# A change to a kernel

A Trainium2 kernel in raw Bass. Each change is traced through the code before it is run; then its result is given, and at the end why.

## The inputs

From the reference program:

~~~python
D_MODEL = 1024
BATCH = 1
SEQ = 512
DEPTH = 2
N_MIXERS = 2
N_POOL_LAYERS = (DEPTH + N_MIXERS - 1) // N_MIXERS
N_MLA_LAYERS = DEPTH // N_MIXERS
EXPAND = 2
POOL_WIDTH = EXPAND * D_MODEL
POOL_WINDOWS = (2, 4, 8, 16)
N_POOL_GROUPS = len(POOL_WINDOWS)
POOL_GROUP = POOL_WIDTH // N_POOL_GROUPS
N_HEADS = 16
QK_NOPE_DIM = 128
QK_ROPE_DIM = 64
QK_HEAD_DIM = QK_NOPE_DIM + QK_ROPE_DIM
V_HEAD_DIM = 128
Q_LORA_RANK = 384
KV_LORA_RANK = 256
MLA_WIDTH = N_HEADS * V_HEAD_DIM
MLA_IN_WIDTH = Q_LORA_RANK + KV_LORA_RANK + QK_ROPE_DIM + MLA_WIDTH
ROPE_THETA = 10000.0
Q_BLOCK = 128
EPS = 1e-6
DEPTH_2 = 1
CHUNK = 64
SGU_CHUNK = 128
HEAD_DIM = 64
D_ATTN = D_MODEL // 2
N_ATTN_HEADS = D_ATTN // HEAD_DIM
D_SGU = D_MODEL // 2
SGU_GROUP_DIM = 64
N_SGU_GROUPS = D_SGU // SGU_GROUP_DIM
D_MIX = D_ATTN + D_SGU
D_IN = 3 * D_ATTN + N_ATTN_HEADS + 2 * D_SGU
D_FF = -(-8 * D_MODEL // (3 * 256)) * 256
_drawn_inputs = setup_inputs
def setup_inputs(seed=0):
    out = dict(first_inputs(seed))
    for name, value in second_inputs(seed + 1).items():
        if name != "x":
            out[name + "_2"] = value
    return out
def setup_inputs(seed=0):
    import zlib
    import numpy as np
    out = dict(_drawn_inputs(seed))
    spreads = {}
    factors = {'pool_norm': 3.101,
     'pool_scale': 4.881,
     'mla_norm': 8.0,
     'mla_q_norm': 8.0,
     'mla_kv_norm': 8.0,
     'sgu_ln_g_2': 5.489,
     'sgu_ln_b_2': 32.084}
    for name, (base, spread) in spreads.items():
        noise = np.random.default_rng([zlib.crc32(name.encode()), seed]).standard_normal(out[name].shape)
        drawn = base * np.exp(spread * noise) if base else spread * noise
        out[name] = __import__('jax').numpy.asarray(drawn.astype(out[name].dtype))
    for name, factor in factors.items():
        out[name] = (out[name] * factor).astype(out[name].dtype)
    return out
~~~

## The kernel

This version passes the check below. Parts that the changes do not touch are left out, as marked.

~~~python
from contextlib import ExitStack
import numpy as np
import concourse.bass as bass
from concourse import mybir
P = 128
S = 512
NB = S // P
D = 1024
DC = D // P
POOL_W = 2048
WINDOWS = (2, 4, 8, 16)
PAD = max(WINDOWS)
PC = POOL_W // P
# ... lines 14 to 28 left out
SC = D_SGU // P
SGU_HALF = 64
FF = 2816
# ... lines 32 to 38 stand in the diff
RIGHT = ("b11", "t4", "b21", "t2", "b22", "t3", "t1")
ROW_PARTS = (("a11", "a22"), ("a12",), ("s4", "s2"), ("s3", "s1"))
ROWS = len(ROW_PARTS)
# ... lines 42 to 57 left out
COLUMN_SIZES = (("pool_norm", DC), ("pool_scale", PC), ("mla_norm", DC), ("q_norm", QC), ("kv_norm", KC),
# ... lines 59 to 65 left out
TILE = {name: sum(n for _, n in TILE_SIZES[:i]) for i, (name, _) in enumerate(TILE_SIZES)}
N_TILES = sum(n for _, n in TILE_SIZES)
# ... lines 68 to 73 left out
QUARTER = D_SGU // 2
GATED = QUARTER + FOX_HEADS
WIDE = 4 * GATED
WIDE_TILES = (MIXED["z", 0], MIXED["z", 1])
# ... lines 78 to 82 left out
RING = 4
RAW = 2
HALF_D = D // 2
# ... lines 86 to 144 left out
def sweep(engine, n, tail=0, first=0):
    turn_1, turns = max(1, -(-first // RING)), (n - tail) // RING
    done = min(turn_1 * RING, n)
    for unit in range(first, done):
        yield 0, unit
    if turns > turn_1 + 1:
        with engine.Fori(turn_1, turns) as turn:
            for j in range(RING):
                yield turn, j
        done = turns * RING
    for unit in range(done, n):
        yield 0, unit
def starts(turn, j, n):
    return isinstance(turn, int) and j < n
class NormSemaphores:
    def __init__(self, sem, stage, before, chunks, common):
        self.before, self.chunks = before, chunks
        self.mean, self.prepared, self.inv, self.xg_hi, self.xg_lo = common
# ... lines 163 to 165 left out
class HeadSemaphores:
    def __init__(self, sem, kind):
        self.scores = sem(f"{kind}_scores")
        self.peaks = sem(f"{kind}_peaks")
        self.exped = sem(f"{kind}_exped")
        self.transposed = sem(f"{kind}_transposed")
        self.prob_t_hi = sem(f"{kind}_prob_t_hi")
# ... lines 173 to 179 stand in the diff
    X = mybir.AxisListType.X
    ctx = ExitStack()
    with ctx:
# ... lines 183 to 186 left out
        def place(kib, name, shape, dtype=f32):
            with ExitStack() as s:
                if kib:
                    s.enter_context(nc.sbuf_tensor(f"below_{name}", [P, int(kib * 256)], f32))
                return s.enter_context(nc.sbuf_tensor(name, shape, dtype))
        def plain(ap):
            return ap.bitcast(f32)
        raw = sb("raw", [P, RAW, WIDE])
        w_hi = sb("w_hi", [P, RING, WIDE], f32r)
        w_lo = sb("w_lo", [P, RING, WIDE], f32r)
# ... lines 197 to 203 left out
        ones = sb("ones", [P, P])
# ... lines 205 to 217 left out
        branch_sq = sb("branch_sq", [P, NB])
        branch_inv = sb("branch_inv", [P, NB])
        x = place(0, "x", [P, DC, S])
# ... lines 221 to 226 stand in the diff
        pooled = place(112, "pooled", [P, PC, S])
        y_hi = place(48, "y_hi", [P, PC, S], f32r)
        y_lo = place(16, "y_lo", [P, PC, S], f32r)
        out_w_hi, out_w_lo = (place(80 + 8 * i, f"out_w_{i}", [P, 2, D], f32r) for i in range(2))
        out_sums, out_parts = place(96, "out_sums", [P, 2, D]), place(104, "out_parts", [P, 4, S // 2])
# ... lines 232 to 247 left out
        zx = [place(at, f"zx_{i}", [P, n, 2, S], f32r) for i, (at, n) in enumerate(ZX_PARTS)]
# ... lines 249 to 290 left out
        bank = [ctx.enter_context(nc.psum_tensor(f"bank{b}", [P, S], f32)) for b in range(8)]
        MEAN_BANK = 7
        def col(name, k=0):
            at = COLUMNS[name] + k
            return cols[:, at:at + 1]
        tile_loaded = [sem(f"tile_loaded_{i}") for i in range(RAW)]
        tile_hi, tile_lo, tile_used = sem("tile_hi"), sem("tile_lo"), sem("tile_used")
        half_loaded, half_hi, half_lo = sem("half_loaded"), sem("half_hi"), sem("half_lo")
        cols_in, small_in, ln_in = sem("cols_in"), sem("small_in"), sem("ln_in")
        patterns, made = sem("patterns"), sem("made")
        x_loaded = [sem(f"x_loaded_{i}") for i in range(4)]
# ... lines 302 to 342 left out
        attn_hi_done, attn_lo_done = sem("attn_hi_done"), sem("attn_lo_done")
        attn_squared, attn_summed, attn_mean, attn_prepared, attn_inv_done = (sem(n) for n in ("attn_squared", "attn_summed", "attn_mean", "attn_prepared", "attn_inv_done"))
# ... lines 345 to 352 stand in the diff
        out_summed, OUT_SUMMED = angle_ready, 2
        out_cast, OUT_CAST = table_done, 2
# ... lines 355 to 365 left out
        def wait_unit(engine, u):
            if ends_tile(u):
                engine.wait_ge(tile_used, unit_tile(u) + 1)
# ... lines 369 to 387 left out
        def row(p, r):
            s, width = row_slot(p, r), HALF_D * len(ROW_PARTS[r])
            if s < RING:
                return w_hi[:, s, 0:width], w_lo[:, s, 0:width]
            return wx_hi[:, s - RING, 0:width], wx_lo[:, s - RING, 0:width]
        def pair_raw(p):
            return raw_x if (p - FRONT) % 2 else raw
        def row_raw(p, r):
            return pair_raw(p)[:, int(r > 0), 0:HALF_D * len(ROW_PARTS[r])] if r < ROWS - 1 else s31_sum[:]
        def wait_loaded(engine, p):
            n, odd = divmod(p - FRONT, 2)
            for i in range(RAW):
                if odd:
                    engine.wait_ge(odd_loaded[i], 16 * (n + 2))
                else:
                    engine.wait_ge(tile_loaded[i], 16 * (RAW_BEFORE[i] + n + 1))
# ... lines 404 to 408 left out
            return right_hi[:, i], right_lo[:, i]
        def both(ap):
# ... lines 411 to 427 stand in the diff
                    if isinstance(turn, int) and j in WIDE_TILES:
                        sp.dma_start(raw[:, j % RAW, :], stream_wide[j - WIDE_TILES[0]]).then_inc(tile_loaded[j % RAW], 16)
                    else:
                        sp.dma_start(raw[:, j % RAW, 0:D], stream[turn * RING + j]).then_inc(tile_loaded[j % RAW], 16)
            def rope_rows(g, part, halves):
                if part == 0:
                    sp.wait_ge(turned_hi_done, 2 * g + 2)
                else:
                    sp.wait_ge(turned_lo_done, 2 * g + 2)
                for i in halves:
                    source, at = (turned_hi, turned_lo)[part], HALF * (2 * part + i)
                    for h in range(GH):
                        sp.dma_start(plain(rope_q[at:at + HALF, g % 2, h, :]),
                                     plain(source[HALF * h:HALF * h + HALF, i, :])).then_inc(rope_q_in, 16)
            def reload(i):
                first, n = ZX_AT.index((i, 0)), ZX_PARTS[i][1]
                sp.dma_start(plain(zx[i][:]), xg_spill[:, first:first + n, :, :]).then_inc(zx_back, 16)
            def out_loads(stage):
                for j in range(7, PC - 1):
                    kind, i = OUT_TILES[stage][j - RAW]
# ... lines 448 to 454 stand in the diff
                load(turn, j)
            for i in range(5 * GROUPS + 1):
# ... lines 457 to 462 left out
            sp.wait_ge(mla.scores, 3 * 12)
            sp.wait_ge(zx_spilled, 32)
            sp.wait_ge(rope_q_in, 256 * GROUPS)
# ... lines 466 to 468 left out
            sp.wait_ge(tile_used, group_tile(GROUPS - 1, GH) + 1)
            reload(3)
            def stack_head(h):
                pair, rows, slot = h // 2, slice(FOX_D * (h % 2), FOX_D * (h % 2 + 1)), plain(stacked[:, h % 2])
                sp.wait_ge(qk_lo, 2 * pair + 2)
                if h == 0:
                    sp.wait_ge(c_ready, 1)
                    sp.wait_ge(stacked_ones, 1)
                if h >= 2:
                    sp.wait_ge(fox.scores, 3 * (h - 1))
                for at, which, source in ((0, 0, fq_hi), (FOX_D, 0, fq_lo), (0, 1, fq_hi), (0, 2, fk_hi), (FOX_D, 2, fk_hi),
                                          (0, 3, fk_lo)):
                    sp.dma_start(slot[at:at + FOX_D, which, :], plain(source[rows, pair, :])).then_inc(head_stacked[h % 2], 16)
                for at, which, part in ((FOX_D, 1, 0), (FOX_D + 2, 3, 2)):
                    sp.dma_start(slot[at:at + 2, which, :], plain(c_parts[h:h + 1, part:part + 2, :])).then_inc(head_stacked[h % 2], 16)
# ... lines 484 to 493 left out
            sp.wait_ge(fox.scores, 3 * FOX_HEADS)
            sp.dma_start(x[:], spill).then_inc(x_back, 16)
            for turn, j in sweep(sp, FIRST_ROW, first=TILE["mix"] + 26):
                load(turn, j)
            for p in range(FRONT, FC):
                if p == FRONT:
                    sp.wait_ge(tile_lo, FIRST_ROW)
                elif p > FRONT + 1:
                    sp.wait_ge(tile_lo, row_count(p - 2, 2))
                for i in range(RAW):
                    landed = odd_loaded[i] if (p - FRONT) % 2 else tile_loaded[i]
                    sp.dma_start(pair_raw(p)[:, :, HALF_D * i:HALF_D * (i + 1)],
                                 stream[TILE["ffn_up"] + 2 * p + i].rearrange("p (a b) -> p a b", a=2)).then_inc(landed, 16)
            for d in range(FC):
                sp.wait_ge(tile_lo, row_count(FC - 1 - (FC - 1 - FRONT) % 2, 2) if d < RAW else DOWN_ROW + d - RAW + 1)
                sp.dma_start(raw[:, d % RAW, 0:D], stream[TILE["ffn_down"] + d]).then_inc(tile_loaded[d % RAW], 16)
            for i in (*range(2 * NB - 2), 2 * NB - 1):
                store(sp, i)
            sp.wait_ge(stored, 16 * 2 * NB)
        @block.gpsimd
        def _(pool):
# ... lines 515 to 524 left out
            def low_tiles(n, first=0):
                for turn, j in sweep(pool, n, first=first):
                    pool.wait_ge(tile_hi, turn * RING + (j + 1))
                    width = WIDE if isinstance(turn, int) and j in WIDE_TILES else D
                    pool.tensor_tensor(w_lo[:, j % RING, 0:width], raw[:, j % RAW, 0:width], plain(w_hi[:, j % RING, 0:width]),
                                       ALU.subtract).then_inc(tile_lo, 1)
            def turn_rows(g):
                pool.wait_ge(unit_evac, evacuated(("rope", g, 0)))
                pool.wait_ge(rope_copied, g)
                for i, (t, table, op) in enumerate(((turned_1, sin, ALU.subtract), (turned_2, cos, ALU.add))):
                    pool.tensor_tensor(rope_t[:], rope_2[:], table[:], ALU.mult).then_inc(turn_steps, 1)
                    pool.wait_ge(turn_steps, 2 * g - 1 + i)
                    pool.tensor_tensor(t[:], t[:], rope_t[:], op).then_inc(turned, 1)
                    pool.wait_ge(turned, 2 * g + i + 1)
# ... lines 539 to 546 stand in the diff
                turn_rows(g)
            low_tiles(TILE["mla_out"] + 1, first=first)
            first = TILE["mla_out"] + 1
            for n, chunks in enumerate((range(0, 4), range(4, 6), range(6, 8), ())):
# ... lines 551 to 553 left out
                for k in chunks:
                    pool.wait_ge(y_hi_done, PC + k + 1)
                    pool.tensor_tensor(y_lo[:, k, :], z[:, k, :], plain(y_hi[:, k, :]), ALU.subtract).then_inc(y_lo_done, 1)
# ... lines 557 to 559 left out
            for b in range(NB):
                pool.wait_ge(zvn_hi_done, b + 1)
                pool.tensor_tensor(zvn_lo[:, b, :], zv[:, b, :], plain(zvn_hi[:, b, :]), ALU.subtract).then_inc(zvn_lo_done, 1)
# ... lines 563 to 565 left out
            pool.wait_ge(tile_lo, DOWN_ROW)
            for d in range(FC):
                pool.wait_ge(tile_hi, DOWN_ROW + d + 1)
                s = DOWN_SLOT[d % RING]
                pool.tensor_tensor(w_lo[:, s, 0:D], raw[:, d % RAW, 0:D], plain(w_hi[:, s, 0:D]),
                                   ALU.subtract).then_inc(tile_lo, 1)
        @block.scalar
        def _(act):
# ... lines 574 to 578 left out
            def split_tile(stage, turn, j):
                t = TILE[stage] + j + AHEAD
                if isinstance(turn, int) and t >= N_TILES:
                    return
                act.wait_ge(tile_loaded[t % RAW], turn * (16 * RING // RAW) + 16 * (t // RAW + 1))
                if not starts(turn, t, RING):
                    act.wait_ge(tile_used, turn * RING + (t - RING + 1))
                width = WIDE if isinstance(turn, int) and t in WIDE_TILES else D
                act.activation(w_hi[:, t % RING, 0:width], raw[:, t % RAW, 0:width], ACT.Copy).then_inc(tile_hi, 1)
            def gained_chunk(n, k, xg, gain):
                act.wait_ge(n.x_ready, k + 1)
                act.activation(xg[:, k, :], x[:, k, :], ACT.Copy, scale=gain(k)).then_inc(n.xg_hi, 1)
# ... lines 591 to 598 left out
            def norm_root(n):
                act.wait_ge(n.prepared, n.before + 1)
                act.activation(inv[:], mean_sq[:], ACT.Sqrt).then_inc(n.inv, 1)
# ... lines 602 to 624 stand in the diff
                    norm_root(norm["pool"])
                elif n > 1:
                    act.wait_ge(pooled_ready, n - 1)
                    act.activation(pooled_hi[:, POOL_ORDER[n - 2], :], pooled[:, POOL_ORDER[n - 2], :], ACT.Copy).then_inc(pooled_hi_done, 1)
            for n in range(PC):
                split_tile("pool_z", 0, n)
                if n == 0:
                    act.wait_ge(pooled_ready, PC - 1)
                    act.activation(pooled_hi[:, POOL_ORDER[PC - 2], :], pooled[:, POOL_ORDER[PC - 2], :], ACT.Copy).then_inc(pooled_hi_done, 1)
# ... lines 634 to 637 left out
                if n == 0:
                    act.wait_ge(pooled_ready, PC)
                    act.dma_start(pos_i[:], positions).then_inc(pos_in, 16)
                    act.activation(pooled_hi[:, POOL_ORDER[PC - 1], :], pooled[:, POOL_ORDER[PC - 1], :], ACT.Copy).then_inc(pooled_hi_done, 1)
# ... lines 642 to 646 left out
            def y_high(k, before=0):
                act.wait_ge(mla.out if before else y_ready, k + 1)
                act.activation(y_hi[:, k, :], z[:, k, :], ACT.Copy).then_inc(y_hi_done, 1)
            def out_stage(stage, n, gained, square, first=0):
                def weight_casts(i):
# ... lines 652 to 654 left out
                    for r in range(2):
                        act.activation(out_w_hi[:, r, :], out_sums[:, r, :], ACT.Copy).then_inc(out_cast, 1)
                def copy_first(i):
# ... lines 658 to 661 left out
                    act.activation(out_parts[:, 0, :], cells(stage, i)[0][:, TOKENS[0]], ACT.Copy, scale=-1.0).then_inc(first_copied, 1)
                split_tile(stage, 0, first)
                done = 4 * (stage == "mla_out")
                for i, t in enumerate(T_ORDER):
                    act.wait_ge(t_summed, T_SUMMED + done + i + 1)
                    act.activation(out_t_hi[:, t], out_t[:, t], ACT.Copy).then_inc(t_cast, 1)
# ... lines 668 to 697 left out
            def unit_high(u):
# ... lines 699 to 704 left out
                act.activation(target[:, j, :], bank[UNIT_BANK[UNIT[u]]][:], ACT.Copy).then_inc(unit_hi, 1)
            def prepare_tile(g, i):
                for n, (kind, k) in enumerate(GROUP_TILES[i]):
                    if kind != "rope":
                        unit_high((kind, g, k))
                    elif by_scalar((kind, g, k)):
# ... lines 711 to 713 left out
                        act.activation(rope_2[:], bank[UNIT_BANK[UNIT[(kind, g, k)]]][:], ACT.Copy).then_inc(rope_copied, 1)
# ... lines 715 to 723 left out
            def turn_split(g):
# ... lines 725 to 727 left out
                for i, t in enumerate((turned_1, turned_2)):
                    act.activation(turned_hi[:, i, :], t[:], ACT.Copy).then_inc(turned_hi_done, 1)
            act.dma_start(spill, x[:]).then_inc(x_spilled, 16)
            for u in range(LC + 1 + ZN):
# ... lines 732 to 736 left out
                if u == 1:
                    act.wait_ge(norm["mla"].xg_lo, norm["mla"].chunks + DC)
                    for i, part in enumerate((mla_xg_hi, mla_xg_lo)):
                        act.dma_start(xg_spill[:, :, i, :], plain(part[:])).then_inc(zx_spilled, 16)
# ... lines 741 to 743 left out
                if u == LC + 1:
# ... lines 745 to 748 left out
                    act.activation(rope_k_hi[:], bank[5][:], ACT.Copy).then_inc(rope_k_hi_done, 1)
                if u == LC + 3:
                    for i in range(LC):
                        act.wait_ge(lat_ready, i + 1)
                        act.activation(lat_hi[:, i, :], lat[:, i, :], ACT.Copy).then_inc(lat_hi_done, 1)
# ... lines 754 to 770 left out
            def normalise_last(h, target, before=0):
                b = NB - 1
                act.wait_ge(sum_inverted, before + h + 1)
                act.activation(target[:, ROW[b]:ROW[b + 1]], target[:, ROW[b]:ROW[b + 1]], ACT.Copy,
                               scale=inv_sum[:, h % 2, b:b + 1]).then_inc(probs, 1)
# ... lines 776 to 815 left out
            def mix_square_chunk(k):
# ... lines 817 to 820 left out
                act.activation(mix_sq[:, k % 2, 1, :] if k else mix_sqsum[:, 1, :], x[:, k, :], ACT.Square,
                               scale=col("final_norm", k)).then_inc(n.squared, 1)
# ... lines 823 to 833 left out
            def sgu_evacuate(c):
                act.wait_ge(tile_used, MIXED["z", 2 * c + 1] + 1)
                half = slice(QUARTER * (c % 2), QUARTER * (c % 2 + 1))
                for b in range(NB):
                    source = bank[2 + b][:, 0:QUARTER] if c == 0 else bank[6 + b // 2][:, QUARTER * (b % 2):QUARTER * (b % 2 + 1)]
                    act.activation((zv, zu)[c // 2][:, b, half], source, ACT.Copy,
                                   scale=inv_t[:, b:b + 1]).then_inc(z_evac, 1)
# ... lines 841 to 1043 left out
            act.activation(y_out[:, NB - 1, 0:HALF_D], y_out[:, NB - 1, 0:HALF_D], ACT.Copy,
                           scale=fin_inv[:, NB - 1:NB]).then_inc(fin_root, 1)
# ... lines 1046 to 1050 left out
        def _(dve):
# ... lines 1052 to 1060 left out
            def sum_chunk(n, k, pairs):
                if k:
                    dve.wait_ge(n.squared, len(pairs) * (k + 1))
                    if k >= 2:
                        dve.wait_ge(n.summed, len(pairs) * (k - 1))
                    for total, square in pairs:
                        dve.tensor_tensor(total, total, square(k), ALU.add).then_inc(n.summed, 1)
# ... lines 1068 to 1074 left out
            def take(stage, m):
                dve.wait_ge(tile_used, TILE[stage] + out_at(stage, "first", m) + 1)
                dve.tensor_tensor(x[:, m, :], out_bank(stage, CHUNK_BANK[stage][m])[:], x[:, m, :], ALU.add).then_inc(bank_taken, 1)
            def right_operands(stage, ready, y_count):
# ... lines 1079 to 1093 left out
                def t_block_low(i):
                    dve.wait_ge(t_cast, T_CAST + done + T_ORDER.index(i) + 1)
                    dve.tensor_tensor(out_t_lo[:, i], out_t[:, i], plain(out_t_hi[:, i]), ALU.subtract).then_inc(t_cut, 1)
                y_block_low(2, 0)
                t_block_low(3)
                dve.tensor_tensor(y_lo[:, 12:16, :], z[:, 12:16, :], plain(y_hi[:, 12:16, :]), ALU.subtract).then_inc(t_cut, 1)
# ... lines 1100 to 1108 left out
            def weight_sums(stage, i):
                p, t = out_pair(stage, i), TILE[stage] + out_at(stage, "direct", i)
                for u in (t, t + 1):
                    dve.wait_ge(tile_loaded[u % RAW], 16 * (u // RAW + 1))
                dve.wait_ge(out_cut, OUT_CUT + 2 * p)
                direct, crossed = raw[:, t % RAW, 0:D], raw[:, (t + 1) % RAW, 0:D]
                dve.tensor_tensor(halves(out_sums[:, 1, :]), halves(direct), both(crossed[:, HALF_D:D]), ALU.add).then_inc(out_summed, 1)
                dve.wait_ge(out_summed, OUT_SUMMED + OUT_SUMS * p + 1)
                dve.tensor_tensor(out_sums[:, 0, HALF_D:D], out_sums[:, 1, HALF_D:D], direct[:, 0:HALF_D], ALU.add).then_inc(out_summed, 1)
                dve.wait_ge(out_summed, OUT_SUMMED + OUT_SUMS * p + 2)
                dve.tensor_tensor(out_sums[:, 0, 0:HALF_D], out_sums[:, 0, HALF_D:D], crossed[:, 0:HALF_D], ALU.add).then_inc(out_summed, 1)
            def residual(stage, n, xg_hi, xg_lo, gain, pairs):
                def take_last(m):
                    dve.wait_ge(tile_used, TILE[stage] + out_at(stage, "second", m) + 1)
                    dve.tensor_tensor(x[:, m, :], out_bank(stage, CHUNK_BANK[stage][m])[:], x[:, m, :], ALU.add).then_inc(n.x_ready, 1)
                def weight_lows(i):
                    p = out_pair(stage, i)
                    for r in range(2):
                        dve.wait_ge(out_cast, OUT_CAST + 2 * p + r + 1)
                        dve.tensor_tensor(out_w_lo[:, r, :], out_sums[:, r, :], plain(out_w_hi[:, r, :]), ALU.subtract).then_inc(out_cut, 1)
# ... lines 1129 to 1191 left out
            def rope_angles(i):
                if i == 0:
                    dve.wait_ge(pos_in, 16)
                    settle(dve.tensor_copy(angle[:], pos_i[:]))
                    settle(dve.tensor_scalar(angle[:], angle[:], col("inv_freq"), None, ALU.mult))
# ... lines 1197 to 1202 left out
                for part in TWO_PI_PARTS[1:]:
                    settle(dve.scalar_tensor_tensor(reduced[:], turns_of[:], -part, reduced[:], ALU.mult, ALU.add))
                if i:
                    settle(dve.tensor_scalar(reduced[:], reduced[:], TWO_PI / 4, None, ALU.add))
                dve.tensor_scalar(reduced[:], reduced[:], 3.1415925, -3.1415925, ALU.min, ALU.max).then_inc(angle_ready, 1)
            dve.memset(ones[:], 1.0).then_inc(made, 1)
# ... lines 1209 to 1227 stand in the diff
                              cols[:, COLUMNS["mix_norm"]:COLUMNS["mix_norm"] + DC], ALU.mult).then_inc(made, 1)
            for i in range(2):
                settle(dve.memset(u_pad[:, i, 0:PAD], 0.0))
            dve.wait_ge(n.inv, n.before + 1)
            def pooled_low(c):
                dve.wait_ge(pooled_hi_done, PC)
                dve.tensor_tensor(pooled_lo[:, c, :], pooled[:, c, :], plain(pooled_hi[:, c, :]),
                                  ALU.subtract).then_inc(pooled_lo_done, 1)
            for c in range(PC):
                window = WINDOWS[POOL_ORDER[c] // PG]
                u = u_pad[:, c % 2, :]
                dve.wait_ge(tile_used, TILE["pool_u"] + c + 1)
# ... lines 1240 to 1253 left out
            for c in range(PC):
                dve.wait_ge(tile_used, TILE["pool_z"] + c + 1)
# ... lines 1256 to 1259 left out
            def y_low(c):
                dve.wait_ge(y_hi_done, c + 1)
                dve.tensor_tensor(y_lo[:, c, :], z[:, c, :], plain(y_hi[:, c, :]), ALU.subtract).then_inc(y_lo_done, 1)
            for c in range(PC):
                if c % 2:
                    dve.wait_ge(tile_used, TILE["pool_group"] + c // 2 + 1)
# ... lines 1266 to 1277 left out
            def unit_low(u):
                kind, g, j = u
                hi, lo = {"k": (k_hi, k_lo), "q": (q_hi, q_lo), "v": (v_hi, v_lo)}[kind]
                dve.wait_ge(unit_hi, hi_units(u))
                dve.tensor_tensor(lo[:, j, :], bank[UNIT_BANK[UNIT[u]]][:], plain(hi[:, j, :]), ALU.subtract).then_inc(unit_evac, 1)
# ... lines 1283 to 1299 left out
            def turned_low(g):
                for i, t in enumerate((turned_1, turned_2)):
                    dve.wait_ge(turned_hi_done, 2 * g + i + 1)
                    dve.tensor_tensor(turned_lo[:, i, :], t[:], plain(turned_hi[:, i, :]), ALU.subtract).then_inc(turned_lo_done, 1)
# ... lines 1304 to 1309 left out
            for u in range(LC + 1 + ZN):
                if u == EARLY:
                    prepare_tile(0, 0)
                dve.wait_ge(tile_used, TILE["mla_in"] + u + 1 + int(u >= EARLY))
# ... lines 1314 to 1339 left out
                if u == LC + 2:
# ... lines 1341 to 1345 left out
                    dve.tensor_tensor(rope_k_lo[:], bank[5][:], plain(rope_k_hi[:]), ALU.subtract).then_inc(rope_k_lo_done, 1)
                if u == LC + 4:
                    for c in range(LC):
                        dve.wait_ge(lat_hi_done, c + 1)
                        dve.tensor_tensor(lat_lo[:, c, :], lat[:, c, :], plain(lat_hi[:, c, :]), ALU.subtract).then_inc(lat_lo_done, 1)
# ... lines 1351 to 1427 left out
            def qk_low(m):
                hi, lo = ((fq_hi, fq_lo), (fk_hi, fk_lo))[m % 2]
# ... lines 1430 to 1600 left out
            def right_low(name, source, done):
                hi, lo = right(name)
# ... lines 1603 to 1606 left out
            def row_low(p, r):
                dve.wait_ge(tile_hi, row_count(p, r))
                hi, lo = row(p, r)
# ... lines 1610 to 1675 left out
            def act_low(d):
                dve.wait_ge(act_hi_done, d + 1)
                dve.tensor_tensor(act_lo[:, d % ACT_RING, :], acts[:, d, :], plain(act_hi[:, d % ACT_RING, :]), ALU.subtract).then_inc(act_lo_done, 1)
# ... lines 1679 to 1714 left out
            for b in range(NB):
                if b:
                    final_block(b - 1)
                if b == NB - 1:
                    dve.wait_ge(fin_squared, 2 * b + 1)
                    dve.tensor_tensor(y_out[:, b, 0:HALF_D], bank[(4 + 2 * b) % 8][:], gain_row[:, 0:HALF_D],
                                      ALU.mult).then_inc(last_gained, 1)
# ... lines 1722 to 1728 left out
        def _(pe):
            def three(target, a_hi, a_lo, b_hi, b_lo, start, stop):
                pe.matmul(target, a_hi, b_hi, start=start, stop=False)
                pe.matmul(target, a_hi, b_lo, start=False, stop=False)
                return pe.matmul(target, a_lo, b_hi, start=False, stop=stop)
            def wblock(t, i, width=P):
                return w_hi[:, t % RING, width * i:width * (i + 1)], w_lo[:, t % RING, width * i:width * (i + 1)]
            def wait_tile(turn, t):
                pe.wait_ge(tile_lo, turn * RING + (t + 1))
            def projection(stage, turn, j, b, xg_hi, xg_lo, first=None):
                t = TILE[stage] + j
                wait_tile(turn, t)
                for k in range(DC):
                    if first is not None:
                        pe.wait_ge(first.xg_lo, first.chunks + k + 1)
                    last = three(b[:], *wblock(t, k), xg_hi[:, k, :], xg_lo[:, k, :], k == 0, k == DC - 1)
                last.then_inc(tile_used, 1)
            def mean(sem_in, value, total, b, sem_out):
                pe.wait_ge(sem_in, value)
                pe.matmul(b[:], ones[:], total, start=True, stop=True).then_inc(sem_out, 1)
            def out_tile(stage, j, part):
# ... lines 1750 to 1758 left out
                if part[-1] == 7:
                    last.then_inc(tile_used, 1)
# ... lines 1761 to 1800 left out
            def out_product(stage, n, first=0):
                taken = BANK_TAKEN + 2 * out_pair(stage, 0)
                for j, (kind, i) in enumerate(OUT_TILES[stage]):
                    if (kind, i) == ("first", 4) and stage == "pool_out":
# ... lines 1805 to 1814 left out
                        elif kind == "second":
                            pe.wait_ge(t_cut, T_CUT + OUT_CUTS * (1 + (stage == "mla_out")))
                        out_tile(stage, j, range(8))
# ... lines 1818 to 1848 stand in the diff
            for i in range(PC * PG // 8):
                t = TILE["pool_group"] + i
# ... lines 1851 to 1853 left out
                for half in range(2):
# ... lines 1855 to 1859 left out
                    for k in range(PG):
                        last = three(bank[c % 4][:], *wblock(t, PG * half + k), pooled_hi[:, PG * group + k, :],
                                     pooled_lo[:, PG * group + k, :], k == 0, k == PG - 1)
                    last.then_inc(tile_used if half else half_tile, 1)
            out_product("pool_out", norm["mla"])
            def unit(u):
# ... lines 1866 to 1877 left out
                if kind == "v":
                    for c in range(KC):
                        hi, lo = wblock(t, c, S)
# ... lines 1881 to 1887 left out
                last.then_inc(tile_used if ends_tile(u) else unit_done, 1)
# ... lines 1889 to 1950 left out
            def late_gate(n):
# ... lines 1952 to 1961 left out
                last.then_inc(tile_used, 1)
# ... lines 1963 to 2171 left out
            def half_product(p, name, b, half):
# ... lines 2173 to 2175 left out
                hi, lo = row(p, r)
# ... lines 2177 to 2220 left out
            for k in range(FC - LAST):
# ... lines 2222 to 2226 left out
                last.then_inc(tile_used, 1)
# ... lines 2228 to 2235 left out
def kernel(x, positions, pool_norm, pool_w_in, pool_w_group, pool_scale, pool_w_out, mla_norm, mla_w_in,
# ... lines 2237 to 2244 left out
        np.asarray(a)[0] for a in (
            x, positions, pool_norm, pool_w_in, pool_w_group, pool_scale, pool_w_out, mla_norm, mla_w_in,
            mla_q_norm, mla_w_q_b, mla_kv_norm, mla_w_kv_b, mla_w_out, mix_norm_g_2, w_in_2, b_f_2, sgu_ln_g_2,
            sgu_ln_b_2, w_s_2, b_s_2, out_norm_g_2, w_out_2, ffn_norm_g_2, w_gate_up_2, w_down_2))
    final_norm, final_norm_2 = np.asarray(final_norm), np.asarray(final_norm_g_2)
    stream = np.zeros((N_TILES, P, 8 * P), np.float32)
# ... lines 2251 to 2296 left out
    stream_wide = np.zeros((len(WIDE_TILES), P, WIDE), np.float32)
    for c in range(4):
        at = gates + FOX_HEADS + (D_SGU if c < 2 else 0) + QUARTER * (c % 2)
        for k in range(DC):
            part = rows(w_in, k)[:, at:at + QUARTER]
            if c == 0:
                stream_wide[k // 4, :, GATED * (k % 4):GATED * (k % 4) + QUARTER] = part
                stream_wide[k // 4, :, GATED * (k % 4) + QUARTER:GATED * (k % 4 + 1)] = rows(w_in, k)[:, gates:gates + FOX_HEADS]
            else:
                put(MIXED["z", 2 * c + k // 4], QUARTER * (k % 4), part)
# ... lines 2307 to 2312 left out
    for n in range(FC):
        outputs(TILE["ffn_up"] + 2 * n, w_gate_up[:, P * n:P * (n + 1)])
        outputs(TILE["ffn_up"] + 2 * n + 1, w_gate_up[:, FF + P * n:FF + P * (n + 1)])
        if n >= FRONT:
            t = stream[TILE["ffn_up"] + 2 * n + 1]
            t[:] = np.concatenate([t[:, HALF_D:], t[:, :HALF_D]], axis=1)
    def as_columns(v):
        return v.reshape(-1, P).T
    inv_freq = (1.0 / (10000.0 ** (np.arange(0, ROPE, 2, dtype=np.float32) / np.float32(ROPE)))).astype(np.float32)
    sign = np.repeat(np.array([-1, 1, -1, 1], np.float32), HALF)
    columns = np.concatenate([as_columns(v) for v in (
        pool_norm, pool_scale, mla_norm, mla_q_norm, mla_kv_norm, final_norm, mix_norm, out_norm, ffn_norm,
# ... lines 2325 to 2330 stand in the diff
        "columns": columns,
        "counts_in": counts,
        "positions_in": np.tile(positions, (P, 1)),
# ... lines 2334 to 2339 stand in the diff
    args = [nc.dram_tensor(k, v.shape, mybir.dt.from_np(v.dtype), kind="ExternalInput").ap() for k, v in arrays.items()]
    spill = nc.dram_tensor("spill", (P, DC, S), mybir.dt.float32, kind="Internal").ap()
    xg_spill = nc.dram_tensor("xg_spill", (P, DC, 2, S), mybir.dt.float32, kind="Internal").ap()
    out = nc.dram_tensor("out", (P, NB, D), mybir.dt.float32, kind="ExternalOutput").ap()
    build(nc, *args, spill, xg_spill, out)
    r = run_bass_kernel_spmd(nc, [arrays], core_ids=[0])
    return r.results[0]["out"].transpose(1, 0, 2).reshape(1, S, D)
~~~

## The check

Each version is built for the chip and then run in the instruction-level simulator with its race detector on. The run must end, and the outputs must be finite and agree with the reference within bounds. A version can fail by a data race, a semaphore race, a deadlock, NaN or inf, wrong values, a read of memory that it has not written, or a refusal by the build. The simulator fills memory that was never written with NaN and refuses most reads of bytes that still belong to an earlier tile.

## Change 1, to the kernel above

~~~diff
--- before.py
+++ after.py
@@ -32,7 +32,7 @@
 FC = FF // P
 EPS = 1e-6
 WARM = 12
-FILL = 6
+OPENING = 3
 POOL_BANKS = 7
 FRONT = 4
 PRODUCTS = ("a11", "a22", "a12", "s2", "s4", "s3", "s1")
@@ -173,7 +173,7 @@
         self.prob_t_lo = sem(f"{kind}_prob_t_lo")
         self.weighted = sem(f"{kind}_weighted")
         self.out = sem(f"{kind}_out")
-def build(nc, x_in, stream, columns, counts_in, positions, rows_in, w_s, stream_wide, spill, xg_spill, out):
+def build(nc, x_in, stream, columns, counts_in, positions, rows_in, w_s, stream_wide, stream_first, spill, xg_spill, out):
     f32, f32r, i32 = mybir.dt.float32, mybir.dt.float32r, mybir.dt.int32
     ACT = mybir.ActivationFunctionType
     ALU = mybir.AluOpType
@@ -221,6 +221,7 @@
         z = place(16, "z", [P, PC, S])
         pool_xg_hi, pool_xg_lo = (place(48 + 16 * i, f"pool_xg_{i}", [P, DC, S], f32r) for i in range(2))
         pooled_hi, pooled_lo = (place(80 + 32 * i, f"pooled_{i}", [P, PC, S], f32r) for i in range(2))
+        raw_first = place(80, "raw_first", [P, DC, OPENING, P])
         pool_sq, pool_sqsum = place(144, "pool_sq", [P, 2, S]), place(148, "pool_sqsum", [P, S])
         u_pad = place(144, "u_pad", [P, 2, PAD + S])
         sum_a, sum_b = place(148.25, "sum_a", [P, PAD + S]), place(150.5, "sum_b", [P, PAD + S])
@@ -345,8 +346,8 @@
         ffn_evac, gate_silu, act_ready, act_hi_done, act_lo_done = (sem(n) for n in ("ffn_evac", "gate_silu", "act_ready", "act_hi_done", "act_lo_done"))
         odd_loaded = x_loaded[:RAW]
         summed, combined = sem("weights_summed"), sem("products_combined")
-        copied, COPIED_BEFORE = half_hi, 1
-        last_gained, GAINED_BEFORE = half_lo, 1
+        copied, COPIED_BEFORE = half_hi, DC - OPENING
+        last_gained, GAINED_BEFORE = half_lo, DC - OPENING
         t_summed, T_SUMMED = pooled_ready, PC
         t_cast, T_CAST = pooled_hi_done, PC
         t_cut, T_CUT = pooled_lo_done, PC
@@ -411,17 +412,22 @@
             return ap.unsqueeze(1).to_broadcast([P, 2, ap.shape[-1]])
         def halves(ap):
             return ap.rearrange("p (a b) -> p a b", a=2)
+        OPENING_PIECES = (0, 1), (1, 2), (2, 4), (4, 8)
+        opening_loaded = half_loaded, tile_loaded[0], tile_loaded[1], tile_loaded[0]
+        def opening_cut(k, early, late):
+            return (early, k + 1) if k < DC - OPENING else (late, k - (DC - OPENING) + 1)
         TOKENS = slice(0, S // 2), slice(S // 2, S)
         CHUNKS = slice(0, DC // 2), slice(DC // 2, DC)
         block = ctx.enter_context(nc.Block())
         @block.sync
         def _(sp):
-            sp.dma_start(raw[:, 0, 0:HALF_D], stream[0, :, 0:HALF_D]).then_inc(half_loaded, 16)
-            for i in range(4):
-                sp.dma_start(x[:, 2 * i:2 * i + 2, :], x_in[:, 2 * i:2 * i + 2, :]).then_inc(x_loaded[i], 16)
-                if i == 0:
-                    sp.dma_start(raw[:, 0, HALF_D:D], stream[0, :, HALF_D:]).then_inc(tile_loaded[0], 16)
-            sp.dma_start(raw[:, 1, 0:D], stream[1]).then_inc(tile_loaded[1], 16)
+            for i, (first, last) in enumerate(OPENING_PIECES):
+                if i == OPENING:
+                    sp.wait_ge(tile_loaded[0], 16)
+                sp.dma_start(raw_first[:, first:last], stream_first[:, first:last]).then_inc(opening_loaded[i], 16)
+                sp.dma_start(x[:, first:last, :], x_in[:, first:last, :]).then_inc(x_loaded[i], 16)
+            sp.wait_ge(tile_loaded[OPENING % RAW], 16)
+            sp.dma_start(raw[:, OPENING % RAW, 0:D], stream[OPENING]).then_inc(tile_loaded[OPENING % RAW], 16)
             def load(turn, j):
                 if not starts(turn, j, RAW):
                     sp.wait_ge(tile_lo, turn * RING + (j - RAW + 1))
@@ -448,7 +454,7 @@
                     if kind in ("direct", "crossed"):
                         sp.wait_ge(out_summed, OUT_SUMMED + OUT_SUMS * (out_pair(stage, i) + 1))
                     load(0, TILE[stage] + j)
-            for turn, j in sweep(sp, TILE["pool_out"] + 7):
+            for turn, j in sweep(sp, TILE["pool_out"] + 7, first=OPENING + 1):
                 load(turn, j)
             out_loads("pool_out")
             for turn, j in sweep(sp, TILE["heads"], first=TILE["pool_out"] + PC - 1):
@@ -539,8 +545,8 @@
                 for i, t in enumerate((turned_1, turned_2)):
                     pool.wait_ge(turned_hi_done, 2 * g + i + 1)
                     pool.tensor_tensor(turned_lo[:, i, :], t[:], plain(turned_hi[:, i, :]), ALU.subtract).then_inc(turned_lo_done, 1)
-            pool.wait_ge(tile_lo, 2)
-            first = 2
+            pool.wait_ge(tile_lo, OPENING)
+            first = OPENING
             for g in range(1, GROUPS):
                 low_tiles(group_tile(g, 0) + AHEAD + 1, first=first)
                 first = group_tile(g, 0) + AHEAD + 1
@@ -602,23 +608,23 @@
             act.dma_start(cols[:], columns).then_inc(cols_in, 16)
             act.dma_start(counts[:], counts_in).then_inc(small_in, 16)
             act.dma_start(b_f[:], rows_in[:, 0:FOX_HEADS]).then_inc(small_in, 16)
-            act.wait_ge(half_loaded, 16)
-            act.activation(w_hi[:, 0, 0:HALF_D], raw[:, 0, 0:HALF_D], ACT.Copy).then_inc(half_hi, 1)
-            act.wait_ge(cols_in, 16)
             n = norm["pool"]
-            for k in range(DC):
-                if k == 2:
-                    act.wait_ge(tile_loaded[0], 16)
-                    act.activation(w_hi[:, 0, HALF_D:D], raw[:, 0, HALF_D:D], ACT.Copy).then_inc(tile_hi, 1)
-                act.wait_ge(x_loaded[k // 2], 16)
-                act.activation(pool_xg_hi[:, k, :], x[:, k, :], ACT.Copy, scale=col("pool_norm", k)).then_inc(n.xg_hi, 1)
-            split_tile("pool_u", 0, -2)
-            for k in range(DC):
+            def opening_square(k):
                 if k >= 3:
                     act.wait_ge(n.summed, k - 2)
                 act.activation(pool_sq[:, k % 2, :] if k else pool_sqsum[:], x[:, k, :], ACT.Square).then_inc(n.squared, 1)
-                if k == 3:
-                    split_tile("pool_u", 0, -1)
+            for k in range(DC):
+                i = next(i for i, (first, last) in enumerate(OPENING_PIECES) if first <= k < last)
+                act.wait_ge(opening_loaded[i], 32 if i == OPENING else 16)
+                act.activation(w_hi[:, 0:OPENING, P * k:P * (k + 1)], raw_first[:, k], ACT.Copy).then_inc(opening_cut(k, half_hi, tile_hi)[0], 1)
+                if k == 0:
+                    act.wait_ge(cols_in, 16)
+                act.wait_ge(x_loaded[i], 16)
+                act.activation(pool_xg_hi[:, k, :], x[:, k, :], ACT.Copy, scale=col("pool_norm", k)).then_inc(n.xg_hi, 1)
+                if k >= 2:
+                    opening_square(k - 2)
+            opening_square(DC - 2)
+            opening_square(DC - 1)
             for n in range(PC):
                 split_tile("pool_u", 0, n)
                 if n == 0:
@@ -1209,19 +1215,20 @@
             dve.wait_ge(patterns, 6)
             for i in range(2):
                 dve.tensor_tensor(fold[:, ROPE * i:ROPE * (i + 1)], ident[:, 0:ROPE], ident[:, ROPE:P], ALU.add).then_inc(made, 1)
-            dve.wait_ge(half_hi, 1)
-            dve.tensor_tensor(w_lo[:, 0, 0:HALF_D], raw[:, 0, 0:HALF_D], plain(w_hi[:, 0, 0:HALF_D]), ALU.subtract).then_inc(half_lo, 1)
-            dve.wait_ge(cols_in, 16)
             n = norm["pool"]
+            pool_pairs = [(pool_sqsum[:], lambda c: pool_sq[:, c % 2, :])]
             for k in range(DC):
-                if k == 2:
-                    dve.wait_ge(tile_hi, 1)
-                    dve.tensor_tensor(w_lo[:, 0, HALF_D:D], raw[:, 0, HALF_D:D], plain(w_hi[:, 0, HALF_D:D]), ALU.subtract).then_inc(tile_lo, 1)
+                dve.wait_ge(*opening_cut(k, half_hi, tile_hi))
+                w = w_lo[:, 0:OPENING, P * k:P * (k + 1)]
+                dve.tensor_tensor(w, raw_first[:, k], plain(w_hi[:, 0:OPENING, P * k:P * (k + 1)]),
+                                  ALU.subtract).then_inc(opening_cut(k, half_lo, tile_lo)[0], 1)
+                if k == 0:
+                    dve.wait_ge(cols_in, 16)
                 low_chunk(n, k, pool_xg_hi, pool_xg_lo, lambda c: col("pool_norm", c))
-            dve.wait_ge(tile_hi, 2)
-            dve.tensor_tensor(w_lo[:, 1, 0:D], raw[:, 1, 0:D], plain(w_hi[:, 1, 0:D]), ALU.subtract).then_inc(tile_lo, 1)
-            for k in range(DC):
-                sum_chunk(n, k, [(pool_sqsum[:], lambda c: pool_sq[:, c % 2, :])])
+                if k >= 3:
+                    sum_chunk(n, k - 3, pool_pairs)
+            for k in range(DC - 3, DC):
+                sum_chunk(n, k, pool_pairs)
             norm_mean(n, bank[MEAN_BANK])
             dve.wait_ge(small_in, 32)
             dve.tensor_tensor(gain12[:], cols[:, COLUMNS["final_norm"]:COLUMNS["final_norm"] + DC],
@@ -1818,31 +1825,30 @@
             pe.wait_ge(made, 1)
             for i in range(WARM):
                 pe.matmul(bank[7][:, 0:P], ones[:], ones[:], start=True, stop=True)
-            def first_tile(n):
+            def first_tiles_by_chunk(n):
+                tiles = range(OPENING)
                 for k in range(DC):
-                    if k == 2:
-                        for i in range(FILL):
-                            pe.matmul(bank[7][:, 0:P], ones[:], ones[:], start=True, stop=True)
-                    if k % 4 == 0:
-                        pe.wait_ge(half_lo if k == 0 else tile_lo, 1)
+                    hi, lo = ([wblock(j, k)[part] for j in tiles] for part in range(2))
                     pe.wait_ge(n.xg_hi, k + 1)
-                    hi, lo = wblock(0, k)
-                    pe.matmul(bank[0][:], hi, pool_xg_hi[:, k, :], start=k == 0, stop=False)
-                    pe.matmul(bank[0][:], lo, pool_xg_hi[:, k, :], start=False, stop=False)
-                for k in range(DC):
+                    for j in tiles:
+                        pe.matmul(bank[j][:], hi[j], pool_xg_hi[:, k, :], start=k == 0, stop=False)
+                    pe.wait_ge(*opening_cut(k, half_lo, tile_lo))
+                    for j in tiles:
+                        pe.matmul(bank[j][:], lo[j], pool_xg_hi[:, k, :], start=False, stop=False)
                     pe.wait_ge(n.xg_lo, k + 1)
-                    last = pe.matmul(bank[0][:], wblock(0, k)[0], pool_xg_lo[:, k, :], start=False, stop=k == DC - 1)
-                last.then_inc(tile_used, 1)
+                    for j in tiles:
+                        last = pe.matmul(bank[j][:], hi[j], pool_xg_lo[:, k, :], start=False, stop=k == DC - 1)
+                        if k == DC - 1:
+                            last.then_inc(tile_used, 1)
             n = norm["pool"]
-            first_tile(n)
-            projection("pool_u", 0, 1, bank[1], pool_xg_hi, pool_xg_lo)
-            wait_tile(0, 2)
+            first_tiles_by_chunk(n)
+            wait_tile(0, OPENING)
             for k in range(DC):
-                if k == DC // 2:
+                if k == 1:
                     mean(n.summed, DC - 1, pool_sqsum[:], bank[MEAN_BANK], n.mean)
-                last = three(bank[2][:], *wblock(2, k), pool_xg_hi[:, k, :], pool_xg_lo[:, k, :], k == 0, k == DC - 1)
+                last = three(bank[OPENING][:], *wblock(OPENING, k), pool_xg_hi[:, k, :], pool_xg_lo[:, k, :], k == 0, k == DC - 1)
             last.then_inc(tile_used, 1)
-            for j in range(3, 2 * PC):
+            for j in range(OPENING + 1, 2 * PC):
                 if j >= POOL_BANKS:
                     pe.wait_ge(in_evac, j - POOL_BANKS + 1)
                 projection("pool_u", 0, j, bank[j % POOL_BANKS], pool_xg_hi, pool_xg_lo)
@@ -2325,6 +2331,7 @@
         b_s, np.tile(inv_freq, GH), sign)], axis=1)
     counts = np.tile((1.0 / np.arange(1, PAD + 1)).astype(np.float32), (P, 1))
     lines = np.tile(np.concatenate([b_f, ln_g, ln_b, final_norm_2]), (P, 1))
+    first = np.stack([stream[TILE["pool_u"] + j].reshape(P, DC, P) for j in range(OPENING)], axis=2)
     arrays = {
         "x_in": x.T.reshape(DC, P, S).transpose(1, 0, 2),
         "stream": stream,
@@ -2334,6 +2341,7 @@
         "lines": lines,
         "w_s": w_s.transpose(2, 0, 1).reshape(P, SGU_G * P),
         "stream_wide": stream_wide,
+        "stream_first": first,
     }
     arrays = {k: np.ascontiguousarray(v) for k, v in arrays.items()}
     nc = bacc.Bacc("TRN2", target_bir_lowering=False, num_devices=1)
~~~

### Trace

1. Hunks in order.
   - `FILL` goes, `OPENING = 3` comes; `build` gains `stream_first`.
   - `raw_first` is placed at 80 KiB.
   - `COPIED_BEFORE` and `GAINED_BEFORE` go from 1 to `DC - OPENING`.
   - New `OPENING_PIECES`, `opening_loaded`, `opening_cut`.
   - SP: four weight pieces and four x pieces, then tile 3 into `raw`; the sweep starts at 4.
   - Pool: low tiles start at 3.
   - ACT: per-chunk casts of tiles 0 to 2, gains and squares interleaved.
   - DVE: the matching lows, with sums interleaved.
   - PE: tiles 0 to 2 by chunk into banks 0 to 2, tile 3 into bank 3, the mean at k == 1.
   - Host: builds `first` and adds it to `arrays`.

2. Host layout. `stream[j].reshape(P, DC, P)` stacked on axis 2 gives (128, 8, 3, 128), the shape of `raw_first`. Keys run x_in, stream, columns, counts, positions, lines, w_s, stream_wide, stream_first, then `spill`; the signature has the same order. Chunk k of tile j is columns 128k to 128k+127, which is what `wblock(j, k)` reads.

3. Space. `raw_first` is 8·3·128·4 = 12288 bytes per partition, 80 to 92 KiB. It lies inside `pooled_hi` (80 to 112), so the top does not grow. `pool_xg` ends at 80 and `pool_sq` starts at 144. Does the first `pooled_hi` write overrun a live read? ACT writes it after `act.wait_ge(pooled_ready, n - 1)`. DVE produces pooled chunks after `dve.wait_ge(tile_used, ...)`, and PE raises `tile_used` only after `half_lo` 5 and `tile_lo` 3, thus after every DVE low; ACT's own casts precede those lows. Ordered. Other tenants at 80 KiB (such as `out_w_hi`) come with the output stage or later.

4. DMA semaphores. Piece 0 raises `half_loaded` to 16, piece 1 `tile_loaded[0]` to 16, piece 2 `tile_loaded[1]` to 16. Piece 3 raises `tile_loaded[0]` to 32. Can two in-flight DMAs mix on one semaphore, which the Trainium skill's DMA page warns of? SP does `wait_ge(tile_loaded[0], 16)` before piece 3 and `wait_ge(tile_loaded[1], 16)` before tile 3, so each count is full first. Final counts are 32 and 32, as with tiles 0 to 3 before. `split_tile` at n = 0 takes t = 3 (the old call with -2 made t = 1, so `AHEAD` is 3) and waits `tile_loaded[1]` for 16·(1+1) = 32: met by tile 3.

5. SP sweep with `first=4`: `turn_1` = 1, `done` = 4, no python units, then Fori from 1. Tile 4 waits `tile_lo` 4+0-1 = 3, which is the end of the opening lows, hence after ACT's wait for 32 on `tile_loaded[0]`. Tile 5 waits `tile_lo` 4, so tile 3 has left raw slot 1. Tile 3 itself goes into `raw[:, 1]`, which nothing used earlier. Closed.

6. ACT and DVE cut counts. `opening_cut`: k = 0..4 raise the half semaphore to 1..5; k = 5, 6, 7 raise `tile_hi`/`tile_lo` to 1, 2, 3. So tile 3 is number 4 in both. Pool waits `tile_lo` 3, then its sweep with first = 3 yields unit 3 and waits `tile_hi` 4. The aliases `copied` and `last_gained` start from 5, matching `half_hi` and `half_lo`.

7. Does the interleaving deadlock? ACT at k squares k-2; DVE at k sums k-3.
   - ACT k = 5 squares 3 and needs `summed` 1, from DVE k = 4. That needs `half_hi` 5, `xg_hi` 5 and `squared` 2, all issued by ACT by k = 4.
   - ACT k = 6 squares 4 and needs `summed` 2, from DVE k = 5, needing `tile_hi` 1, `xg_hi` 6, `squared` 3: all ahead of ACT's block.
   - ACT k = 7 squares 5 and needs 3, from DVE k = 6 with `tile_hi` 2 and `squared` 4.
   - The trailing squares 6 and 7 need 4 and 5, from DVE k = 7 and `sum_chunk(5)`; the latter needs `squared` 6, done at ACT k = 7.
   No cycle. The two `pool_sq` slots: square 3 reuses slot 1 after sum 1. Closure `n` in `opening_square` is still `norm["pool"]` at every call; the rebinding loop comes later.

8. x pieces: chunk k waits `x_loaded[i]` of its own piece, 16 each; squares read chunks already waited for. The later `odd_loaded` counts start from the same 16. `cols_in` is waited for at k == 0 before the first gain on both engines. The body of `low_chunk` is left out; its printed use takes the x chunk after its gain.

9. PE opening. The hi matmuls follow only `pe.wait_ge(n.xg_hi, k + 1)`, while the w_hi chunk has its completion on `half_hi`/`tile_hi`. Can PE read w_hi early? ACT issues the cast of chunk k just before the gain of chunk k, and the gain carries the increment. The Trainium skill states ScalarE is strict FIFO and that engine-attached updates fire on completion; the gain (512 elements) finishes behind the cast. That the detector accepts it rests on in-order completion within ACT, which the skill does not state outright for ACT. The lo matmuls wait for `half_lo` or `tile_lo`, and xg_lo has its own wait.

10. PSUM. Banks 0, 1, 2 each hold one group: start at k == 0 on the hi product, then flags clear until stop at k == 7. Different banks, so no group's clearing touches another. `tile_used` rises 1, 2, 3 from the last matmul of tiles 0, 1, 2, after all uses of each slot; matmuls complete in program order. Tile 4's cast into slot 0 waits `tile_used` 1. Tile 3 waits `tile_lo` 4 and uses bank 3; j = 4..6 use banks 4 to 6 and j = 7 waits `in_evac` 1.

11. The mean at k == 1 waits `summed` 7, which depends only on ACT and DVE (step 7), so tile 3's open group in bank 3 just pauses. It writes bank 7, last written by the warm-up on the same queue. Removing the `FILL` matmuls takes no wait away. xg reads for tile 3 are covered by the `xg_lo` 8 wait.

12. Operands: cast output `w_hi[:, 0:3, 128k:...]` and `raw_first[:, k]` are both [128, 3, 128], start in one quadrant and lie in SBUF, on ACT and DVE; the f32r output matches the old casts.

13. Weighing: counts, slots, banks and wait chains agree. The riskiest access is PE's w_hi read under `n.xg_hi`, closed by ACT's queue order with the gain behind the cast. The expected result is a pass, with a reported race there the main residual risk.

Verdict before the run: it passes the check (chance of passing: 82 in 100).

### Result

The version passed the check.

## Why change 1 passed

A near version failed with a semaphore race:

~~~text
SemaphoreRace: Activation (I-940) waits for semaphore $101 tile_loaded_1 >= 16, which can be met by SP (I-56) (incremented it to 16) and also by SP (I-61) (incremented it to 32): on hardware the wait may pass after either.
~~~

From that version to this one:

~~~diff
--- before.py
+++ after.py
@@ -427,4 +427,5 @@
                 sp.dma_start(raw_first[:, first:last], stream_first[:, first:last]).then_inc(opening_loaded[i], 16)
                 sp.dma_start(x[:, first:last, :], x_in[:, first:last, :]).then_inc(x_loaded[i], 16)
+            sp.wait_ge(tile_loaded[OPENING % RAW], 16)
             sp.dma_start(raw[:, OPENING % RAW, 0:D], stream[OPENING]).then_inc(tile_loaded[OPENING % RAW], 16)
             def load(turn, j):
~~~

The easiest place to break was `tile_loaded[1]`, which counts two loads. Piece 2 of `OPENING_PIECES` raises it to 16 and tile 3 raises it to 32. ACT's opening cast of chunks 2 and 3 waits for 16 on it. The line that keeps this right is `sp.wait_ge(tile_loaded[OPENING % RAW], 16)`: with `OPENING` 3 and `RAW` 2 it is slot 1, so SP issues tile 3 only after piece 2 has counted in full.

The near version differs by that line alone. Its message says Activation's wait for `tile_loaded_1 >= 16` can be met by SP I-56, to 16, and by I-61, to 32. These are piece 2 and, by the differing line, likely tile 3. The rule comes from that message, and the Trainium skill's DMA page gives the chip's reason: with two DMAs in flight on one semaphore, engine increments of the later can fill the count while the earlier is still landing. ACT could then cast stale `raw_first` bytes (not run).

`tile_loaded[0]` has the same shape, 16 for piece 1 and 32 for piece 3. `if i == OPENING:` with its wait for 16 guards it.

The trace in hindsight. The forecast was right. Step 4 decided it: it asked whether two in-flight DMAs share a count and closed both slots with the SP waits, the second of them the very line the near version lacks. Recounted: cuts 5 and 3, sums needed 1 to 5, raw tile 4 after `tile_lo` 3, tile 3 as `tile_hi` 4. Step 13 ranked the `w_hi` read under `n.xg_hi` as riskiest. The run raised no race there, which settles the checker's view only; ACT's completion order on a chip stays with the FIFO statement of step 9. Step 8 rested on `low_chunk`, whose body is left out.

To carry over. When a change makes two DMAs raise one semaphore and a consumer waits for the first count, check that the second DMA starts only after that full count, as with a wait on the issuing queue, or after the consumer's wait has passed.
